# A change to a kernel

A Trainium2 kernel in Tile. Each change is traced through the code before it is run; then its result is given, and at the end why.

## The inputs

From the reference program:

~~~python
D_MODEL = 1024
BATCH = 1
SEQ = 1024
DEPTH = 1
A_HEADS = D_MODEL // 128
A_HEAD_DIM = 64
A_WIDTH = A_HEADS * A_HEAD_DIM
A_PATTERNS = ((128, 1), (512, 4), (2048, 16))
BLK = 128
NEG = -1e30
B_HEADS = D_MODEL // 256
B_EXPAND = 128
B_HEAD_V = 128
B_WIDTH_K = B_HEADS * B_EXPAND
B_WIDTH = B_HEADS * B_HEAD_V
B_CHUNK = 64
FFN_HIDDEN = ((8 * D_MODEL // 3 + 255) // 256) * 256
PLE_DIM = 256
EPS = 1e-6
IN_SIZES = (A_WIDTH, A_WIDTH, A_WIDTH,
            B_WIDTH_K, B_WIDTH_K, B_WIDTH, B_WIDTH,
            D_MODEL, D_MODEL)
IN_TOTAL = sum(IN_SIZES)
IN_SPLITS = [int(s) for s in np.cumsum(IN_SIZES)[:-1]]
kernel_name = "hybrid_dilated_attn_hgrn2_gated_merge"
_first_inputs = setup_inputs
_narrow_inputs = setup_inputs
_drawn_inputs = setup_inputs
def setup_inputs(seed: int = 0) -> dict:
    key = jax.random.key(seed)
    ks = jax.random.split(key, 20)
    nrm = lambda k, shape, fan_in: jax.random.normal(k, shape, jnp.float32) * (fan_in ** -0.5)
    gain = lambda k, shape: 1.0 + 0.01 * jax.random.normal(k, shape, jnp.float32)
    return {
        "x": jax.random.normal(ks[0], (BATCH, SEQ, D_MODEL), jnp.float32),
        "p": jax.random.normal(ks[1], (DEPTH, BATCH, SEQ, PLE_DIM), jnp.float32),
        "norm_mix": gain(ks[2], (DEPTH, D_MODEL)),
        "w_in": nrm(ks[3], (DEPTH, D_MODEL, IN_TOTAL), D_MODEL),
        "hg_lb": 0.1 * jax.random.normal(ks[4], (DEPTH + 1, B_WIDTH_K), jnp.float32),
        "hg_norm": gain(ks[5], (DEPTH, B_HEAD_V)),
        "w_a_up": nrm(ks[6], (DEPTH, A_WIDTH, D_MODEL), A_WIDTH),
        "w_b_up": nrm(ks[7], (DEPTH, B_WIDTH, D_MODEL), B_WIDTH),
        "w_out": nrm(ks[8], (DEPTH, D_MODEL, D_MODEL), D_MODEL),
        "norm_ffn": gain(ks[9], (DEPTH, D_MODEL)),
        "w_gu": nrm(ks[10], (DEPTH, D_MODEL, 2 * FFN_HIDDEN), D_MODEL),
        "w_down": nrm(ks[11], (DEPTH, FFN_HIDDEN, D_MODEL), FFN_HIDDEN),
        "norm_ple": gain(ks[12], (DEPTH, D_MODEL)),
        "w_pe": nrm(ks[13], (DEPTH, PLE_DIM, D_MODEL), PLE_DIM),
        "w_pg": nrm(ks[14], (DEPTH, D_MODEL, D_MODEL), D_MODEL),
        "norm_final": gain(ks[15], (D_MODEL,)),
    }
def setup_inputs(seed=0):
    import zlib
    import numpy as np
    out = dict(_first_inputs(seed))
    spreads = {}
    factors = {}
    for name, (base, spread) in spreads.items():
        noise = np.random.default_rng([zlib.crc32(name.encode()), seed]).standard_normal(out[name].shape)
        drawn = base * np.exp(spread * noise) if base else spread * noise
        out[name] = __import__('jax').numpy.asarray(drawn.astype(out[name].dtype))
    for name, factor in factors.items():
        out[name] = (out[name] * factor).astype(out[name].dtype)
    return out
def setup_inputs(seed=0):
    out = dict(_narrow_inputs(seed))
    wider = {'norm_mix': 8.82, 'hg_norm': 12.0, 'norm_ffn': 9.75, 'norm_ple': 12.0, 'norm_final': 6.44}
    for name, times in wider.items():
        mean = out[name].mean()
        out[name] = (mean + times * (out[name] - mean)).astype(out[name].dtype)
    return out
def setup_inputs(seed=0):
    import zlib
    import numpy as np
    out = dict(_drawn_inputs(seed))
    spreads = {}
    factors = {'norm_ple': 3.035}
    for name, (base, spread) in spreads.items():
        noise = np.random.default_rng([zlib.crc32(name.encode()), seed]).standard_normal(out[name].shape)
        drawn = base * np.exp(spread * noise) if base else spread * noise
        out[name] = __import__('jax').numpy.asarray(drawn.astype(out[name].dtype))
    for name, factor in factors.items():
        out[name] = (out[name] * factor).astype(out[name].dtype)
    return out
~~~

## The kernel

This version passes the check below. Parts that the changes do not touch are left out, as marked.

~~~python
import math
from collections import deque
from contextlib import ExitStack
import numpy as np
import concourse.bass as bass
import concourse.tile as tile
from concourse import mybir
from concourse._compat import with_exitstack
F32 = mybir.dt.float32
F32R = mybir.dt.float32r
U8 = mybir.dt.uint8
AF = mybir.ActivationFunctionType
ALU = mybir.AluOpType
PSUM = bass.MemoryType.PSUM
DRAM = bass.MemoryType.DRAM
P = 128
S = 1024
D = 1024
KD = D // P
NTOK = S // P
AW = 512
NPAIR = 4
HB = 4
FH = 2816
NF = FH // P
GROUPS = (8, 7, 7)
WARM = 12
FILL_A, SCALE_A = (2, 2, 2, 0), (1.2, 1.2, 1.2, 1.2)
FILL_B, SCALE_B = (2, 0, 2, 8), (2.5, 2.5, 2.5, 2.5)
EPS = 1e-6
LEVELS = (64, 32, 16, 8, 4, 2, 1)
V_MIX, V_FFN, V_PLE, V_FIN, V_LB0, V_LB1, V_HGN = 0, 8, 16, 24, 32, 36, 40
NVEC = 41
class Ring:
    count = 0
    def __init__(self, pool, tags):
        self.pool, self.tags, self.n = pool, list(tags), 0
    def next(self, shape, dtype, name):
        tag = self.tags[self.n % len(self.tags)]
        self.n += 1
        Ring.count += 1
        return self.pool.tile(list(shape), dtype, tag=tag, name=f"{name}_{Ring.count}")
class Filler:
    def __init__(self):
        self.queue, self.credit = deque(), 0.0
    def add(self, gen):
        self.queue.append(gen)
        return gen
    def step(self):
        gen = self.queue[0]
        try:
            return next(gen)
        except StopIteration:
            self.queue.popleft()
            return 0.0
    def run(self, us):
        self.credit += us
        while self.queue and self.credit > 0:
            self.credit -= self.step()
        if not self.queue:
            self.credit = 0.0
    def finish(self, gen=None):
        while self.queue if gen is None else gen in self.queue:
            self.step()
    def along(self, chain, scale):
        for us in chain:
            self.run(us * scale)
def drain(gen):
    for _ in gen:
        pass
@with_exitstack
def block_kernel(ctx: ExitStack, tc: tile.TileContext, a: dict, out: bass.AP):
    nc = tc.nc
    pe, dve, act, pool = nc.tensor, nc.vector, nc.scalar, nc.gpsimd
    cp = ctx.enter_context(tc.tile_pool(name="cp", bufs=1))
    sm = ctx.enter_context(tc.tile_pool(name="sm", bufs=8))
    sb = ctx.enter_context(tc.tile_pool(name="sb", bufs=1))
    ps = ctx.enter_context(tc.tile_pool(name="ps", bufs=1, space=PSUM))
    dr = ctx.enter_context(tc.tile_pool(name="dr", bufs=1, space=DRAM))
    def ring(ids):
        return Ring(sb, [f"s{i}" for i in ids])
    def half_ring(ids):
        return Ring(sb, [f"h{i}" for i in ids])
    def pring(*tags):
        return Ring(ps, tags)
    ident = cp.tile([P, P], F32, name="ident")
    ones = cp.tile([P, P], F32, name="ones")
    lmask = cp.tile([P, len(LEVELS), P // 2], U8, name="lmask")
    vec = cp.tile([P, NVEC], F32, name="vec")
    eps = cp.tile([P, 1], F32, name="eps")
    dve.memset(ones, 1.0)
    dve.memset(eps, EPS)
    def f32(t):
        return t.bitcast(F32)
    RAW, HI, LO = ring(range(0, 3)), ring(range(3, 6)), ring(range(6, 9))
    def weight(src, shape, hi_ring=None, lo_ring=None):
        raw = RAW.next(shape, F32, "wr")
        nc.sync.dma_start(raw, src)
        hi = (hi_ring or HI).next(shape, F32R, "wh")
        lo = (lo_ring or LO).next(shape, F32R, "wl")
        pool.tensor_scalar(hi, raw, 1.0, 0.0, ALU.mult, ALU.add)
        dve.tensor_sub(lo, raw, f32(hi))
        return hi, lo
    def weight_parts(src, shape):
        raw, hi, lo = RAW.next(shape, F32, "wr"), HI.next(shape, F32R, "wh"), LO.next(shape, F32R, "wl")
        def part(j):
            ks = slice(4 * j, 4 * j + 4)
            nc.sync.dma_start(raw[:, ks], src[:, ks])
            pool.tensor_scalar(hi[:, ks], raw[:, ks], 1.0, 0.0, ALU.mult, ALU.add)
            dve.tensor_sub(lo[:, ks], raw[:, ks], f32(hi)[:, ks])
        return (hi, lo), part
    def gemm_steps(dst, w, x, c0, n, ks):
        hi, lo = w
        for k in ks:
            xh, xl = x[k]
            pe.matmul(dst, hi[:, k, :], xh[:, c0 : c0 + n], start=(k == ks[0]), stop=False)
            pe.matmul(dst, hi[:, k, :], xl[:, c0 : c0 + n], start=False, stop=False)
            pe.matmul(dst, lo[:, k, :], xh[:, c0 : c0 + n], start=False, stop=(k == ks[-1]))
            yield 3 * 0.214 * n / 512
    def gemm(*args):
        drain(gemm_steps(*args))
    def newton(y, acc, tmp):
        dve.tensor_mul(tmp, y, y)
        dve.scalar_tensor_tensor(tmp, tmp, -0.5, acc, op0=ALU.mult, op1=ALU.mult)
        dve.scalar_tensor_tensor(y, tmp, 1.5, y, op0=ALU.add, op1=ALU.mult)
    def rstd_rep(dst, sq, bank, inv, t1, t2, first=True):
        pe.matmul(bank, ones, sq, start=first, stop=True)
        act.activation(dst, bank, AF.Abs_reciprocal_sqrt, bias=eps, scale=inv)
        act.activation(t1, bank, AF.Identity, bias=eps, scale=inv)
        newton(dst, t1, t2)
    def split_gain(src, gcol, hi, lo):
        act.activation(hi, src, AF.Identity, scale=vec[:, gcol : gcol + 1])
        dve.scalar_tensor_tensor(lo, src, vec[:, gcol : gcol + 1], f32(hi), op0=ALU.mult, op1=ALU.subtract)
    H = ring(range(9, 25))
    SQ = ring([48])
    MS = pring("pt0", "pt1")
    TMP = ring([37, 38])
    w_q0, part_q = weight_parts(a["w_in"][0], [P, KD, P])
    w_k0, part_k = weight_parts(a["w_in"][1], [P, KD, P])
    XR, SQT = ring(range(25, 33)), ring(range(33, 37))
    halves = [slice(0, 512), slice(512, 1024)]
    xg = []
    sqs = SQ.next([P, S], F32, "sqs")
    nc.scalar.dma_start(vec, a["vec"])
    scratch = cp.tile([P, 1], F32, name="scratch")
    act.activation(scratch, eps, AF.Square)
    warm = MS.next([P, 512], F32, "warm")
    for _ in range(WARM):
        pe.matmul(warm[:, :P], ones, ones, start=True, stop=True)
    for k in range(KD):
        xr = XR.next([P, S], F32, "xr")
        h, l = H.next([P, S], F32R, "xh"), H.next([P, S], F32R, "xl")
        for c, cs in enumerate(halves if k == 0 else [slice(0, S)]):
            nc.sync.dma_start(xr[:, cs], a["xT"][k][:, cs])
            if k == 0 and c == 0:
                part_q(0)
            split_gain(xr[:, cs], V_MIX + k, h[:, cs], l[:, cs])
        xg.append((h, l))
        if k in (0, 1, 2):
            (lambda: part_k(0), lambda: part_q(1), lambda: part_k(1))[k]()
        if k == 0:
            act.activation(sqs, xr, AF.Square)
        else:
            sq = SQT.next([P, S], F32, "sq")
            act.activation(sq, xr, AF.Square)
            (pool if k % 2 else dve).tensor_add(sqs, sqs, sq)
    nc.sync.dma_start(ident, a["ident"])
    lm = ring([45]).next([P, len(LEVELS), P // 2], F32, "lm")
    nc.sync.dma_start(lm, a["lmask"])
    dve.tensor_copy(lmask, lm)
    NB = ring([47]).next([P, S], F32, "nb")
    nc.sync.dma_start(NB, a["nb"])
    RS = ring([46])
    rs = RS.next([P, S], F32, "rs")
    t1, t2 = TMP.next([P, S], F32, "t"), TMP.next([P, S], F32, "t")
    for c in range(2):
        cs = slice(c * 512, c * 512 + 512)
# ... lines 178 to 181 left out
    rn = cp.tile([P, NTOK], F32, name="rn")
    rna = cp.tile([P, NTOK], F32, name="rna")
    rnb = cp.tile([P, NTOK], F32, name="rnb")
# ... lines 185 to 187 left out
    MM = pring("b0", "b1", "b2", "sp", "ov")
    QK, VR, PR, PT = ring(range(25, 37)), ring(range(37, 41)), ring(range(41, 45)), ring([45, 48])
    EV, OT = half_ring([0, 1, 2]), half_ring([3])
    ya_dram = dr.tile([NPAIR, P, S], F32, name="ya_dram")
    yb_dram = dr.tile([HB, P, S], F32, name="yb_dram")
    sg_dram = dr.tile([16, P, S], F32, name="sg_dram")
    def proj_chunk(dst, w, c, scale=None):
        cs = slice(c * 512, c * 512 + 512)
        b = MM.next([P, 512], F32, "mm")
        yield from gemm_steps(b, w, xg, c * 512, 512, range(KD))
        if scale is None:
            dve.tensor_mul(dst, b, rs[:, cs])
        else:
            dve.scalar_tensor_tensor(dst, b, scale, rs[:, cs], op0=ALU.mult, op1=ALU.mult)
    def qk_gemm(p, res, wq=None, wk=None):
        halves = [(slice(64 * h, 64 * h + 64), slice(64 - 64 * h, 128 - 64 * h)) for h in range(2)]
        wq = wq or weight(a["w_in"][2 * p], [P, KD, P])
# ... lines 205 to 224 left out
    def nat_gemm(b, wts, t):
        ts_ = slice(t * P, (t + 1) * P)
        for k in range(KD):
            hi, lo = wts[k // 4]
            xh, xl = xg[k]
            pe.matmul(b, xh[:, ts_], hi[:, k % 4, :], start=(k == 0), stop=False)
            pe.matmul(b, xh[:, ts_], lo[:, k % 4, :], start=False, stop=False)
            pe.matmul(b, xl[:, ts_], hi[:, k % 4, :], start=False, stop=(k == KD - 1))
            yield 3 * 0.107
# ... lines 234 to 247 left out
    def gate_gemm(j):
        w = weight(a["w_in"][20 + j], [P, KD, P])
        for c in range(2):
            ev = EV.next([P, 512], F32, "gt")
            yield from proj_chunk(ev, w, c)
            nc.sync.dma_start(sg_dram[(j % 2) * 8 + j // 2][:, c * 512 : c * 512 + 512], ev)
    SEG = {1: (256,), 2: (256,), 3: (384,), 4: (512,), 5: (512, 256), 6: (512, 256), 7: (512, 384), 8: (512, 512)}
    def attend(p, h, qk, vs):
# ... lines 256 to 258 left out
        for g in range(2):
            rows = []
            for i in range(4 * g, 4 * g + 4):
                n = (i + 1) * P
                sp = ps.tile([P, S], F32, tag="sp", name=f"sp{p}{h}{i}")
# ... lines 264 to 270 left out
                m = sm.tile([P, 1], F32, tag="m", name="m")
                den = sm.tile([P, 1], F32, tag="den", name="den")
                rd = sm.tile([P, 1], F32, tag="rd", name="rd")
# ... lines 274 to 283 left out
            ov = ps.tile([P, 512], F32, tag="ov", name=f"ov{p}{h}{g}")
            nj = 4 * g + 4
            def pv(j, c0, pth):
                lv = vs[j // 2][:, j % 2, hh].rearrange("p a d -> p (a d)")
                pe.matmul(ov[:, c0:], lv, pth[:, 0, c0:], start=(j == 0), stop=False)
                pe.matmul(ov[:, c0:], lv, pth[:, 1, c0:], start=False, stop=(j == nj - 1))
            behind = None
            for j in range(nj):
                i0 = max(0, j - 4 * g)
                pt = ps.tile([P, 512], F32, tag=f"pt{j % 2}", name=f"pt{p}{h}{g}{j}")
# ... lines 294 to 309 left out
    HP = pring("sp", "pt0", "pt1", "ov")
    VN = ring(range(25, 29))
    FR, QR, GR, KR = ring([29, 30]), ring([31, 32]), ring([33, 34]), ring([35, 47])
    ER, AR = ring([38, 39, 40]), ring([41])
    QE, KE, KN, ST = ring([42]), ring([43]), ring([44]), ring([45])
    N1, N2, N3 = ring([48]), ring([36]), ring([37])
    lb, oml = cp.tile([P, HB], F32, name="lb"), cp.tile([P, HB], F32, name="oml")
    e0, e1 = cp.tile([P, HB], F32, name="e0"), cp.tile([P, HB], F32, name="e1")
# ... lines 318 to 327 left out
    def ib_gemm(half, vn):
        wts = [weight(a["w_ib"][half, j], [P, 4, 256]) for j in range(2)]
        vn += [VN.next([P, 4, 256], F32, "vn") for _ in range(2)]
        for t in range(NTOK):
            b = MM.next([P, 512], F32, "mm")[:, :256]
            yield from nat_gemm(b, wts, t)
            act.activation(vn[t // 4][:, t % 4, :], b, AF.Identity, scale=rn[:, t : t + 1])
# ... lines 335 to 357 left out
    def hg_head(hd, b, k, q, g, vn):
        v0 = (hd % 2) * P
        vch = lambda c: vn[c // 4][:, c % 4, v0 : v0 + P]
        b3 = b.rearrange("p (n t) -> p n t", n=NTOK)
        A = AR.next([P, NTOK, P], F32, "A")
# ... lines 363 to 372 left out
        def halves_of_blocks(hl):
            view = lambda t: t.rearrange("p (n two h) -> p n two h", two=2, h=hl)
            e = ER.next([P, S], F32, "e")
            ev, bv, kv, qv = view(e), view(b), view(k), view(q)
            ref = bv[:, :, 0, hl - 1 : hl].to_broadcast([P, S // (2 * hl), hl])
            dve.tensor_sub(ev[:, :, 0, :], ref, bv[:, :, 0, :])
            pool.tensor_sub(ev[:, :, 1, :], bv[:, :, 1, :], ref)
            act.activation(e, e, AF.Exp)
            dve.tensor_mul(ev[:, :, 0, :], ev[:, :, 0, :], kv[:, :, 0, :])
            pool.tensor_mul(ev[:, :, 1, :], ev[:, :, 1, :], qv[:, :, 1, :])
            return e
        ahead = [halves_of_blocks(hl) for hl in LEVELS[:2]]
        for l, hl in enumerate(LEVELS):
            e = ahead.pop(0)
            if l + 2 < len(LEVELS):
                ahead.append(halves_of_blocks(LEVELS[l + 2]))
            gp = HP.next([P, 512], F32, "g")
            right = e.rearrange("p (c n two h) -> p c n two h", c=NTOK, two=2, h=hl)[:, :, :, 1, :]
            for c in range(NTOK):
                pe.matmul(gp[:, c * 64 : c * 64 + 64], e[:, c * P : (c + 1) * P], right[:, c], start=True, stop=True)
            dve.copy_predicated(
                A.rearrange("p c (n two h) -> p c n two h", two=2, h=hl)[:, :, :, 1, :],
# ... lines 395 to 398 left out
        eb = sm.tile([P, NTOK], F32, tag="eb", name="eb")
        act.activation(eb, b3[:, :, P - 1], AF.Exp)
        ke = KE.next([P, S], F32, "ke")
        ke3 = ke.rearrange("p (n t) -> p n t", n=NTOK)
        pool.tensor_sub(ke3, b3[:, :, P - 1 : P].to_broadcast([P, NTOK, P]), b3)
        act.activation(ke, ke, AF.Exp)
        pool.tensor_mul(ke, ke, k)
# ... lines 406 to 411 left out
        for c in range(2):
            n = 4 if c == 0 else 3
            tp = HP.next([P, 512], F32, "g")
            for j in range(n):
                cs = slice((4 * c + j) * P, (4 * c + j + 1) * P)
                pe.transpose(tp[:, j * P : (j + 1) * P], ke[:, cs], ident)
            act.copy(kn[:, c * 512 : c * 512 + n * P], tp[:, : n * P])
            yield 1.0
        for c in range(2):
            n = 4 if c == 0 else 3
            dp = HP.next([P, 512], F32, "g")
            for j in range(n):
                ch = 4 * c + j
                cs = slice(ch * P, (ch + 1) * P)
                pe.matmul(dp[:, j * P : (j + 1) * P], kn[:, cs], vch(ch), start=True, stop=True)
                if ch == 0:
                    dve.tensor_copy(st[:, 1, :], dp[:, :P])
                else:
                    dve.scalar_tensor_tensor(
                        st[:, ch + 1, :], st[:, ch, :], eb[:, ch : ch + 1], dp[:, j * P : (j + 1) * P],
# ... lines 432 to 436 left out
        for c in range(2):
            op = HP.next([P, 512], F32, "g")
            for j in range(4):
                ch = 4 * c + j
                cs = slice(ch * P, (ch + 1) * P)
                pe.matmul(op[:, j * P : (j + 1) * P], vch(ch), A[:, ch, :], start=True, stop=(ch == 0))
                if ch:
                    pe.matmul(op[:, j * P : (j + 1) * P], st[:, ch, :], qe[:, cs], start=False, stop=True)
            cs = slice(c * 512, c * 512 + 512)
            act.activation(t1[:, cs], op, AF.Square)
# ... lines 447 to 451 left out
            )
        nc.sync.dma_start(yb_dram[hd], g)
    fill = Filler()
    gates = iter(range(16))
    def add_gates(n):
        for _, j in zip(range(n), gates):
            fill.add(gate_gemm(j))
    qk, vs = [], []
    drain(qk_gemm(0, qk, w_q0, w_k0))
    MM = pring("b0", "b1", "b2")
    drain(v_gemm(0, vs))
    for p in range(NPAIR):
        qk_next, vs_next, need = [], vs, None
        if p + 1 < NPAIR:
            need = fill.add(qk_gemm(p + 1, qk_next))
        else:
            hg0 = {}
            need = fill.add(hg_proj(0, hg0))
# ... lines 470 to 478 left out
    for hd in range(HB):
        hg_next, need = {}, None
        if hd + 1 < HB:
            need = fill.add(hg_proj(hd + 1, hg_next))
# ... lines 483 to 488 left out
    MM = pring("b0", "b1", "b2", "sp", "pt0", "pt1", "ov")
    def mm():
        return MM.next([P, 512], F32, "mm")
    def split(src, hr, lr):
        h, l = hr.next([P, S], F32R, "h"), lr.next([P, S], F32R, "l")
        act.copy(h, src)
        dve.tensor_sub(l, src, f32(h))
        return h, l
    YH, YW, SG = ring(range(25, 41)), ring([41, 42, 43, 44]), ring([45, 46, 47, 48])
    yx = []
    for j in range(8):
        yr = YW.next([P, S], F32, "yr")
        nc.sync.dma_start(yr, ya_dram[j] if j < 4 else yb_dram[j - 4])
        yx.append(split(yr, YH, YH))
    MH = ring(range(9, 25))
    mx = []
    for d in range(KD):
        w = weight(a["w_up"][d], [P, KD, P])
        sa, sb_ = SG.next([P, S], F32, "sa"), SG.next([P, S], F32, "sb")
        nc.sync.dma_start(sa, sg_dram[d])
        nc.sync.dma_start(sb_, sg_dram[8 + d])
        act.activation(sa, sa, AF.Sigmoid)
        act.activation(sb_, sb_, AF.Sigmoid)
        for c in range(2):
            cs = slice(c * 512, c * 512 + 512)
            for sg, k0 in ((sa, 0), (sb_, 4)):
                b = mm()
                gemm(b, w, yx, c * 512, 512, range(k0, k0 + 4))
                dve.tensor_mul(sg[:, cs], b, sg[:, cs])
        pool.tensor_add(sa, sa, sb_)
        mx.append(split(sa, MH, MH))
    x1_dram = dr.tile([KD, P, S], F32, name="x1_dram")
    act_dram = dr.tile([NF, P, S], F32, name="act_dram")
    def pair(r, name):
        return [r.next([P, 512], F32, name) for _ in range(2)]
    def square(d, c, x, sums, sq_ring, eng):
        if d == 0:
            act.activation(sums[c], x, AF.Square)
        else:
            sq = sq_ring.next([P, 512], F32, "sq")
            act.activation(sq, x, AF.Square)
            eng.tensor_add(sums[c], sums[c], sq)
    def token_scale(rs, sums, tmps):
        for c in range(2):
            rstd_rep(rs[c], sums[c], mm(), 1.0 / D, tmps[0], tmps[1])
    def block(slots, src):
        t = slots.next([P, 2, 512], F32R, "B")
        act.copy(t[:, 0], src)
        dve.tensor_sub(t[:, 1], src, f32(t)[:, 0])
        return t
    SUMS, RS2 = half_ring([0, 1]), half_ring([2, 3])
    XS, XG = ring([25, 26]), ring(range(27, 35))
    R11, RT1, R21 = ring(range(35, 39)), ring(range(39, 43)), ring(range(43, 47))
    RT2, RT3, RT4, R22 = (ring(range(9 + 4 * j, 13 + 4 * j)) for j in range(4))
    TT = ring([47, 48])
    sums = pair(SUMS, "sums")
    c0, c1 = halves
    xs, B11, T1, B21 = [], [], [], []
    for d in range(KD):
        x = XS.next([P, S], F32, "x1")
        nc.sync.dma_start(x, a["xT"][d])
        w = weight(a["w_out"][d], [P, KD, P])
        for cs in halves:
            b = mm()
            gemm(b, w, mx, cs.start, 512, range(KD))
            dve.tensor_add(x[:, cs], b, x[:, cs])
        nc.sync.dma_start(x1_dram[d], x)
        g = XG.next([P, S], F32, "xg")
        xs.append(g)
        for c, cs in enumerate(halves):
            act.activation(g[:, cs], x[:, cs], AF.Identity, scale=vec[:, V_FFN + d : V_FFN + d + 1])
        if d < 4:
            B11.append(block(R11, g[:, c0]))
            t = TT.next([P, 512], F32, "tt")
            pool.tensor_sub(t, g[:, c1], g[:, c0])
            T1.append(block(RT1, t))
        else:
            B21.append(block(R21, g[:, c0]))
        for c, cs in enumerate(halves):
            square(d, c, x[:, cs], sums, RS2, pool)
    T2, T3, T4, B22 = [], [], [], []
    TT = ring([25, 26])
    for j in range(4):
        t = TT.next([P, 2, 512], F32, "tt")
        lo_, hi_ = xs[j], xs[4 + j]
        dve.tensor_sub(t[:, 0], hi_[:, c1], lo_[:, c1])
        T3.append(block(RT3, t[:, 0]))
        pool.tensor_add(t[:, 1], t[:, 0], lo_[:, c0])
        T2.append(block(RT2, t[:, 1]))
        dve.tensor_sub(t[:, 0], hi_[:, c0], t[:, 1])
        T4.append(block(RT4, t[:, 0]))
        B22.append(block(R22, hi_[:, c1]))
    QU, SF = ring([3, 4, 5, 6, 7, 8, 25, 26]), ring([47, 48])
    T = ring(range(27, 35))
    UB = (pring("b0", "b1", "b2", "ov"), pring("pt0", "pt1", "sp"))
    rs = None
    def quarter(src):
        q = QU.next([P, 2, 4, P], F32R, "q")
        act.copy(q[:, 0], src)
        dve.tensor_sub(q[:, 1], src, f32(q)[:, 0])
        return q
    def product(dst, q, right, more=False):
        for k in range(4):
            bh, bl = right[k][:, 0], right[k][:, 1]
            pe.matmul(dst, q[:, 0, k], bh, start=not more and k == 0, stop=False, skip_group_check=more)
            pe.matmul(dst, q[:, 0, k], bl, start=False, stop=False, skip_group_check=more)
            pe.matmul(dst, q[:, 1, k], bh, start=False, stop=k == 3, skip_group_check=more)
    def half_tile(name):
        return T.next([P, 512], F32, name)
    for ft in range(NF):
        w0, w1 = RAW.next([P, KD, P], F32, "wg"), RAW.next([P, KD, P], F32, "wu")
        nc.sync.dma_start(w0, a["w_gu"][2 * ft])
        nc.sync.dma_start(w1, a["w_gu"][2 * ft + 1])
        a11, a12, a21, a22 = w0[:, :4], w0[:, 4:], w1[:, :4], w1[:, 4:]
        s12, s34 = SF.next([P, 2, 4, P], F32, "s12"), SF.next([P, 2, 4, P], F32, "s34")
        pool.tensor_add(s12[:, 0], a21, a22)
        pool.tensor_sub(s12[:, 1], s12[:, 0], a11)
        pool.tensor_sub(s34[:, 0], a11, a21)
        pool.tensor_sub(s34[:, 1], a12, s12[:, 1])
        if ft % 2 == 0:
            b1, b2, b3, b4 = (UB[0].next([P, 512], F32, "u") for _ in range(4))
        else:
            b1, b2 = (UB[1].next([P, 512], F32, "u") for _ in range(2))
            b34 = UB[1].next([P, 2, 512], F32, "u")
            b3, b4 = b34[:, 0], b34[:, 1]
        product(b1, quarter(a11), B11)
        product(b4, quarter(s12[:, 0]), T1)
        m1 = half_tile("m1")
        act.copy(m1, b1)
        product(b1, quarter(a12), B21, True)
        product(b2, quarter(s12[:, 1]), T2)
        u2, u3 = half_tile("u2"), half_tile("u3")
        dve.tensor_add(u2, b2, m1)
        product(b3, quarter(s34[:, 0]), T3)
        if rs is None:
            rs = pair(RS2, "rs")
            token_scale(rs, sums, [half_tile("t") for _ in range(2)])
        gs, us = T.next([P, S], F32, "gs"), T.next([P, S], F32, "us")
        dve.tensor_mul(gs[:, c0], b1, rs[0])
        act.activation(gs[:, c0], gs[:, c0], AF.Silu)
        dve.tensor_add(u3, b3, u2)
        dve.tensor_add(us[:, c1], b4, u3)
        product(b3, quarter(a22), T4, True)
        product(b4, quarter(s34[:, 1]), B22, True)
        dve.tensor_add(us[:, c0], b3, u2)
        dve.tensor_add(gs[:, c1], b4, u2)
        pool.tensor_mul(us[:, c1], us[:, c1], rs[1])
        pool.tensor_mul(gs[:, c1], gs[:, c1], rs[1])
        act.activation(gs[:, c1], gs[:, c1], AF.Silu)
        pool.tensor_mul(us[:, c0], us[:, c0], rs[0])
        dve.tensor_mul(us[:, c0], us[:, c0], gs[:, c0])
        dve.tensor_mul(us[:, c1], us[:, c1], gs[:, c1])
        nc.sync.dma_start(act_dram[ft], us)
    ACS = list(range(35, 47)) + list(range(9, 25))
    AC, AR, XA = ring(ACS), ring([27, 28, 29, 30]), ring([31, 32, 33, 34, 25, 26, 47, 48])
    X3 = ring(ACS[16:] + ACS[:2] + [29, 30])
    SQ = ring([27, 28])
    xa, x3 = [], []
    def load_act(ft):
        r = AR.next([P, S], F32, "ar")
        nc.sync.dma_start(r, act_dram[ft])
        return split(r, AC, AC)
    f0 = 0
    for gi, G in enumerate(GROUPS):
        ac = [load_act(ft) for ft in range(f0, f0 + G)]
        f0 += G
        last = f0 == NF
        if last:
            sums = pair(SUMS, "sums")
        for d in range(KD):
            if gi == 0:
                x = XA.next([P, S], F32, "xa")
                nc.sync.dma_start(x, x1_dram[d])
                xa.append(x)
            w = weight(a[f"w_dn{gi}"][d], [P, G, P])
            for cs in halves:
                b = mm()
                gemm(b, w, ac, cs.start, 512, range(G))
                dve.tensor_add(xa[d][:, cs], b, xa[d][:, cs])
            if last:
                h, l = X3.next([P, S], F32R, "xh"), X3.next([P, S], F32R, "xl")
                for c, cs in enumerate(halves):
                    split_gain(xa[d][:, cs], V_PLE + d, h[:, cs], l[:, cs])
                    square(d, c, xa[d][:, cs], sums, SQ, pool)
                x3.append((h, l))
    L = ACS[2:16]
    PX, PW = ring(L[0:4]), ring(L[4:8])
    WH, WL = ring([3, 4, 5, L[8]]), ring([6, 7, 8, L[9]])
    RF, T4 = ring(L[10:12]), ring([27, 28] + L[12:14])
    px = []
    for k in range(2):
        pr = RAW.next([P, S], F32, "pr")
        nc.sync.dma_start(pr, a["pT"][k])
        px.append(split(pr, PX, PX))
    wpe = [weight(a["w_pe"][j], [P, 2, 512], PW, PW) for j in range(2)]
    rs = None
    sumf, rf = RF.next([P, S], F32, "sumf"), RF.next([P, S], F32, "rf")
    def ple(d, w, c0, n):
        nonlocal rs
        cs = slice(c0, c0 + n)
        b = mm()[:, :n]
        gemm(b, w, x3, c0, n, range(KD))
        if rs is None:
            rs = pair(RS2, "rs3")
            token_scale(rs, sums, [T4.next([P, 512], F32, "t") for _ in range(2)])
        hi, lo = wpe[d // 4]
        o = (d % 4) * P
        b2 = mm()[:, :n]
        gemm(b2, (hi[:, :, o : o + P], lo[:, :, o : o + P]), px, c0, n, range(2))
        t = T4.next([P, 512], F32, "t")[:, :n]
        dve.tensor_mul(t, b, rs[c0 // 512][:, c0 % 512 : c0 % 512 + n])
        act.activation(t, t, AF.Sigmoid)
        dve.tensor_mul(t, b2, t)
        x = xa[d][:, cs]
        dve.tensor_add(x, x, t)
        if d == 0:
            act.activation(sumf[:, cs], x, AF.Square)
        else:
            act.activation(t, x, AF.Square)
            if d < KD - 1:
                pool.tensor_add(sumf[:, cs], sumf[:, cs], t)
        act.activation(x, x, AF.Identity, scale=vec[:, V_FIN + d : V_FIN + d + 1])
        return t
    OS = ring(ACS[16:18])
    later = []
    def finish(c0, n, t, last):
        cs = slice(c0, c0 + n)
        t1, t2 = (T4.next([P, 512], F32, "t")[:, :n] for _ in range(2))
        b = mm()[:, :n]
        pe.matmul(b, ones, sumf[:, cs], start=True, stop=False)
        rstd_rep(rf[:, cs], t, b, 1.0 / D, t1, t2, first=False)
        if last:
            for j in range(2):
                o = OS.next([P, 4, n], F32, "o")
                for d in range(4):
                    (pool if d == 3 else dve).tensor_mul(o[:, d, :], xa[4 * j + d][:, cs], rf[:, cs])
                nc.sync.dma_start(out[4 * j : 4 * j + 4, :, cs].rearrange("d p t -> p d t"), o)
            return
        def scaled(d):
            x = xa[d][:, cs]
            (pool if d % 2 else dve).tensor_mul(x, x, rf[:, cs])
            nc.sync.dma_start(out[d][:, cs], x)
        later.extend((scaled, d) for d in range(KD))
    for d in range(4):
        w = weight(a["w_pg"][d], [P, KD, P], WH, WL)
        for cs in halves:
            ple(d, w, cs.start, 512)
    wpg = [weight(a["w_pg"][d], [P, KD, P], WH, WL) for d in range(4, KD)]
    T4 = ring([27, 28] + L[12:14] + [L[4], L[5], 0, 1, 2])
    for c0, n in ((0, 512), (512, 256), (768, 256)):
        for d in range(4, KD):
            t = ple(d, wpg[d - 4], c0, n)
            for f, j in later[:2]:
                f(j)
            del later[:2]
        finish(c0, n, t, c0 == 768)
def _consts():
    r = np.arange(P)[:, None]
    col = np.arange(S)[None, :]
    off = (NTOK - 1 - col // P) * P + r - col % P
    m = ((off >= 0) & (off <= 128)).astype(np.int64)
    m += (off >= 0) & (off <= 512) & (off % 4 == 0)
    m += (off >= 0) & (off <= 2048) & (off % 16 == 0)
    nb = np.where(m > 0, -np.log(np.maximum(m, 1)), 1e30).astype(np.float32)
    s = np.arange(P)[:, None]
    lm = []
    for h in LEVELS:
        right = np.arange(P).reshape(-1, 2, h)[:, 1].reshape(1, -1)
        lm.append((s // (2 * h) == right // (2 * h)) & (s % (2 * h) < h))
    lm = np.stack(lm, 1)
    return nb, lm.astype(np.float32), np.eye(P, dtype=np.float32)
def _tiles(w):
    k, n = w.shape
    return np.ascontiguousarray(w.reshape(k // P, P, n // P, P).transpose(2, 1, 0, 3))
def _strips(w):
    return np.ascontiguousarray(w.reshape(2, 4, P, 2, 256).transpose(3, 0, 2, 1, 4))
def _layout(i):
    i = {k: np.asarray(v) for k, v in i.items()}
# ... lines 767 to 769 left out
    order += [j for h in range(HB) for j in (16 + h, 24 + h, 12 + h)]
    order += [j for d in range(KD) for j in (28 + d, 36 + d)]
    gu = _tiles(i["w_gu"][0]).reshape(2, NF, P, KD, P).transpose(1, 0, 2, 3, 4).reshape(2 * NF, P, KD, P)
    cols = lambda v: v.reshape(-1, P).T
    nb, lm, ident = _consts()
    r = {
        "xT": i["x"][0].T.reshape(KD, P, S),
        "pT": i["p"][0, 0].T.reshape(2, P, S),
        "vec": np.concatenate(
# ... lines 779 to 785 left out
        "w_out": _tiles(i["w_out"][0]),
        "w_gu": gu,
        "w_pe": i["w_pe"][0].reshape(2, P, 2, 512).transpose(2, 1, 0, 3),
        "w_pg": _tiles(i["w_pg"][0]),
    }
    f0 = 0
    for gi, G in enumerate(GROUPS):
        r[f"w_dn{gi}"] = _tiles(i["w_down"][0][f0 * P : (f0 + G) * P])
        f0 += G
    return {k: np.ascontiguousarray(v) for k, v in r.items()}
def kernel(**inputs):
    import concourse.bacc as bacc
    from concourse.bass_utils import run_bass_kernel_spmd
    nc = bacc.Bacc("TRN2", target_bir_lowering=False, num_devices=1)
    arrays = _layout(inputs)
    args = {
        k: nc.dram_tensor(k, v.shape, mybir.dt.from_np(v.dtype), kind="ExternalInput").ap() for k, v in arrays.items()
    }
    o = nc.dram_tensor("outT", (KD, P, S), F32, kind="ExternalOutput").ap()
    with tile.TileContext(nc) as tc:
        block_kernel(tc, args, o)
    r = run_bass_kernel_spmd(nc, [arrays], core_ids=[0])
    y = np.asarray(r.results[0]["outT"]).reshape(D, S)
    return np.ascontiguousarray(y.T).reshape(1, S, D)
~~~

## The check

Each version is built for the chip and then run in the instruction-level simulator with its race detector on. The run must end, and the outputs must be finite and agree with the reference within bounds. A version can fail by a data race, a semaphore race, a deadlock, NaN or inf, wrong values, a read of memory that it has not written, or a refusal by the build. The simulator fills memory that was never written with NaN and refuses most reads of bytes that still belong to an earlier tile. Tile gives a tile its slot at its first write; tiles of one tag take their slots in the order in which the code first writes them, while other ready work may be reordered; a deadlock over slots is found when the kernel is built.

## Change 1, to the kernel above

~~~diff
--- before.py
+++ after.py
@@ -23,7 +23,8 @@
 HB = 4
 FH = 2816
 NF = FH // P
-GROUPS = (8, 7, 7)
+GROUPS = (4, 6, 6, 6)
+KORDER = (0, 4, 1, 5, 2, 6, 3, 7)
 WARM = 12
 FILL_A, SCALE_A = (2, 2, 2, 0), (1.2, 1.2, 1.2, 1.2)
 FILL_B, SCALE_B = (2, 0, 2, 8), (2.5, 2.5, 2.5, 2.5)
@@ -531,19 +532,37 @@
     def token_scale(rs, sums, tmps):
         for c in range(2):
             rstd_rep(rs[c], sums[c], mm(), 1.0 / D, tmps[0], tmps[1])
+    c0, c1 = halves
     def block(slots, src):
         t = slots.next([P, 2, 512], F32R, "B")
         act.copy(t[:, 0], src)
         dve.tensor_sub(t[:, 1], src, f32(t)[:, 0])
         return t
+    def right_b11(f, i, n, slots):
+        return block(slots, f[i][:, c0])
+    def right_t1(f, i, n, slots):
+        dve.tensor_sub(f[i][:, c0], f[i][:, c1], f[i][:, c0])
+        return block(slots, f[i][:, c0])
+    def right_t3(f, i, n, slots):
+        pool.tensor_sub(f[i][:, c1], f[i + n][:, c1], f[i][:, c1])
+        return block(slots, f[i][:, c1])
+    def right_b21(f, i, n, slots):
+        return block(slots, f[i + n][:, c0])
+    def right_b22(f, i, n, slots):
+        return block(slots, f[i + n][:, c1])
+    def right_t4(f, i, n, slots):
+        pool.tensor_sub(f[i + n][:, c1], f[i + n][:, c1], f[i][:, c0])
+        dve.tensor_sub(f[i + n][:, c0], f[i + n][:, c0], f[i + n][:, c1])
+        return block(slots, f[i + n][:, c0])
+    def right_t2(f, i, n, slots):
+        return block(slots, f[i + n][:, c1])
+    RIGHT = (right_b11, right_t1, right_t3, right_b21, right_b22, right_t4, right_t2)
+    RS = [list(range(35 + 4 * j, 39 + 4 * j)) for j in range(3)] + [list(range(9 + 4 * j, 13 + 4 * j)) for j in range(4)]
     SUMS, RS2 = half_ring([0, 1]), half_ring([2, 3])
     XS, XG = ring([25, 26]), ring(range(27, 35))
-    R11, RT1, R21 = ring(range(35, 39)), ring(range(39, 43)), ring(range(43, 47))
-    RT2, RT3, RT4, R22 = (ring(range(9 + 4 * j, 13 + 4 * j)) for j in range(4))
-    TT = ring([47, 48])
+    SLOTS = [ring(r) for r in RS]
     sums = pair(SUMS, "sums")
-    c0, c1 = halves
-    xs, B11, T1, B21 = [], [], [], []
+    xs, right = [], [[] for _ in RIGHT]
     for d in range(KD):
         x = XS.next([P, S], F32, "x1")
         nc.sync.dma_start(x, a["xT"][d])
@@ -557,124 +576,148 @@
         xs.append(g)
         for c, cs in enumerate(halves):
             act.activation(g[:, cs], x[:, cs], AF.Identity, scale=vec[:, V_FFN + d : V_FFN + d + 1])
-        if d < 4:
-            B11.append(block(R11, g[:, c0]))
-            t = TT.next([P, 512], F32, "tt")
-            pool.tensor_sub(t, g[:, c1], g[:, c0])
-            T1.append(block(RT1, t))
-        else:
-            B21.append(block(R21, g[:, c0]))
+        for j in (0, 1) if d < 4 else (2,):
+            right[j].append(RIGHT[j](xs, d % 4, 4, SLOTS[j]))
         for c, cs in enumerate(halves):
             square(d, c, x[:, cs], sums, RS2, pool)
-    T2, T3, T4, B22 = [], [], [], []
-    TT = ring([25, 26])
-    for j in range(4):
-        t = TT.next([P, 2, 512], F32, "tt")
-        lo_, hi_ = xs[j], xs[4 + j]
-        dve.tensor_sub(t[:, 0], hi_[:, c1], lo_[:, c1])
-        T3.append(block(RT3, t[:, 0]))
-        pool.tensor_add(t[:, 1], t[:, 0], lo_[:, c0])
-        T2.append(block(RT2, t[:, 1]))
-        dve.tensor_sub(t[:, 0], hi_[:, c0], t[:, 1])
-        T4.append(block(RT4, t[:, 0]))
-        B22.append(block(R22, hi_[:, c1]))
-    QU, SF = ring([3, 4, 5, 6, 7, 8, 25, 26]), ring([47, 48])
-    T = ring(range(27, 35))
+    for j in range(3, 7):
+        right[j] = [RIGHT[j](xs, i, 4, SLOTS[j]) for i in range(4)]
+    QU, SF, T = ring(range(3, 9)), ring([47, 48]), ring(range(29, 35))
     UB = (pring("b0", "b1", "b2", "ov"), pring("pt0", "pt1", "sp"))
-    rs = None
-    def quarter(src):
-        q = QU.next([P, 2, 4, P], F32R, "q")
+    units = 0
+    def product(dst, src, n, right, more=False):
+        q = QU.next([P, 2, n, P], F32R, "q")
         act.copy(q[:, 0], src)
         dve.tensor_sub(q[:, 1], src, f32(q)[:, 0])
-        return q
-    def product(dst, q, right, more=False):
-        for k in range(4):
+        for k in range(n):
             bh, bl = right[k][:, 0], right[k][:, 1]
             pe.matmul(dst, q[:, 0, k], bh, start=not more and k == 0, stop=False, skip_group_check=more)
             pe.matmul(dst, q[:, 0, k], bl, start=False, stop=False, skip_group_check=more)
-            pe.matmul(dst, q[:, 1, k], bh, start=False, stop=k == 3, skip_group_check=more)
-    def half_tile(name):
-        return T.next([P, 512], F32, name)
-    for ft in range(NF):
-        w0, w1 = RAW.next([P, KD, P], F32, "wg"), RAW.next([P, KD, P], F32, "wu")
-        nc.sync.dma_start(w0, a["w_gu"][2 * ft])
-        nc.sync.dma_start(w1, a["w_gu"][2 * ft + 1])
-        a11, a12, a21, a22 = w0[:, :4], w0[:, 4:], w1[:, :4], w1[:, 4:]
-        s12, s34 = SF.next([P, 2, 4, P], F32, "s12"), SF.next([P, 2, 4, P], F32, "s34")
-        pool.tensor_add(s12[:, 0], a21, a22)
-        pool.tensor_sub(s12[:, 1], s12[:, 0], a11)
-        pool.tensor_sub(s34[:, 0], a11, a21)
-        pool.tensor_sub(s34[:, 1], a12, s12[:, 1])
-        if ft % 2 == 0:
+            pe.matmul(dst, q[:, 1, k], bh, start=False, stop=k == n - 1, skip_group_check=more)
+    def unit(src0, src1, n, right, after=lambda j: None):
+        nonlocal units
+        w0, w1 = RAW.next([P, 2 * n, P], F32, "w0"), RAW.next([P, 2 * n, P], F32, "w1")
+        nc.sync.dma_start(w0, src0)
+        nc.sync.dma_start(w1, src1)
+        a11, a12, a21, a22 = w0[:, :n], w0[:, n:], w1[:, :n], w1[:, n:]
+        s12, s34 = SF.next([P, 2, n, P], F32, "s12"), SF.next([P, 2, n, P], F32, "s34")
+        s1, s2, s3, s4 = s12[:, 0], s12[:, 1], s34[:, 0], s34[:, 1]
+        pool.tensor_add(s1, a21, a22)
+        pool.tensor_sub(s3, a11, a21)
+        pool.tensor_sub(s2, s1, a11)
+        pool.tensor_sub(s4, a12, s2)
+        if units % 2 == 0:
             b1, b2, b3, b4 = (UB[0].next([P, 512], F32, "u") for _ in range(4))
         else:
             b1, b2 = (UB[1].next([P, 512], F32, "u") for _ in range(2))
             b34 = UB[1].next([P, 2, 512], F32, "u")
             b3, b4 = b34[:, 0], b34[:, 1]
-        product(b1, quarter(a11), B11)
-        product(b4, quarter(s12[:, 0]), T1)
-        m1 = half_tile("m1")
+        units += 1
+        m, v = T.next([P, 2, 512], F32, "m"), T.next([P, 2, 512], F32, "v")
+        m1, m5, m7, u = m[:, 0], m[:, 1], v[:, 0], v[:, 1]
+        product(b1, a11, n, right[0])
+        after(0)
         act.copy(m1, b1)
-        product(b1, quarter(a12), B21, True)
-        product(b2, quarter(s12[:, 1]), T2)
-        u2, u3 = half_tile("u2"), half_tile("u3")
-        dve.tensor_add(u2, b2, m1)
-        product(b3, quarter(s34[:, 0]), T3)
+        product(b4, s1, n, right[1])
+        after(1)
+        act.copy(m5, b4)
+        product(b3, s3, n, right[2])
+        after(2)
+        act.copy(m7, b3)
+        pool.tensor_add(m5, m5, m7)
+        product(b1, a12, n, right[3], True)
+        after(3)
+        product(b4, s4, n, right[4], True)
+        after(4)
+        product(b3, a22, n, right[5], True)
+        after(5)
+        product(b2, s2, n, right[6])
+        after(6)
+        dve.tensor_add(u, b2, m1)
+        return b1, b4, b3, m5, u
+    AS = ring([25, 26, 27, 28])
+    staged, f_next = [], 0
+    def stage(G):
+        nonlocal staged, f_next
+        staged = []
+        for ft in range(f_next, f_next + G):
+            t = AS.next([P, S], F32, "as")
+            nc.sync.dma_start(t, act_dram[ft])
+            staged.append(t)
+        f_next += G
+    SLOTS = [ring(r[:3]) for r in RS]
+    right_next = [None] * 7
+    def produce(j):
+        n = len(staged) // 2
+        right_next[j] = [RIGHT[j](staged, i, n, SLOTS[j]) for i in range(n)]
+    rs = None
+    for ft in range(NF):
+        if ft == NF - 1:
+            stage(GROUPS[0])
+        b11, b12, b21, m57, u = unit(
+            a["w_gu"][2 * ft], a["w_gu"][2 * ft + 1], 4, right, produce if ft == NF - 1 else lambda j: None
+        )
         if rs is None:
             rs = pair(RS2, "rs")
-            token_scale(rs, sums, [half_tile("t") for _ in range(2)])
+            token_scale(rs, sums, [T.next([P, 512], F32, "t") for _ in range(2)])
         gs, us = T.next([P, S], F32, "gs"), T.next([P, S], F32, "us")
-        dve.tensor_mul(gs[:, c0], b1, rs[0])
+        dve.tensor_mul(gs[:, c0], b11, rs[0])
         act.activation(gs[:, c0], gs[:, c0], AF.Silu)
-        dve.tensor_add(u3, b3, u2)
-        dve.tensor_add(us[:, c1], b4, u3)
-        product(b3, quarter(a22), T4, True)
-        product(b4, quarter(s34[:, 1]), B22, True)
-        dve.tensor_add(us[:, c0], b3, u2)
-        dve.tensor_add(gs[:, c1], b4, u2)
-        pool.tensor_mul(us[:, c1], us[:, c1], rs[1])
+        dve.tensor_add(gs[:, c1], b12, u)
+        dve.tensor_add(us[:, c0], b21, u)
+        pool.tensor_add(us[:, c1], m57, u)
         pool.tensor_mul(gs[:, c1], gs[:, c1], rs[1])
         act.activation(gs[:, c1], gs[:, c1], AF.Silu)
         pool.tensor_mul(us[:, c0], us[:, c0], rs[0])
+        pool.tensor_mul(us[:, c1], us[:, c1], rs[1])
         dve.tensor_mul(us[:, c0], us[:, c0], gs[:, c0])
         dve.tensor_mul(us[:, c1], us[:, c1], gs[:, c1])
         nc.sync.dma_start(act_dram[ft], us)
-    ACS = list(range(35, 47)) + list(range(9, 25))
-    AC, AR, XA = ring(ACS), ring([27, 28, 29, 30]), ring([31, 32, 33, 34, 25, 26, 47, 48])
-    X3 = ring(ACS[16:] + ACS[:2] + [29, 30])
-    SQ = ring([27, 28])
-    xa, x3 = [], []
-    def load_act(ft):
-        r = AR.next([P, S], F32, "ar")
-        nc.sync.dma_start(r, act_dram[ft])
-        return split(r, AC, AC)
-    f0 = 0
+    T = ring([29, 30, 31])
+    XA = ring([RS[0][3], RS[1][3], RS[2][3], RS[3][3], RS[4][3], RS[5][3], 34, RS[6][3]])
+    X3 = ring([25, 26, 27, 28, 32, 33] + RS[0][:3] + RS[1][:3] + RS[2][:3] + RS[3][:1])
+    AS = ring([25, 26, 27, 28, 32, 33])
+    xa, x3 = {}, {}
+    def left(i):
+        h, l = X3.next([P, S], F32R, "xh"), X3.next([P, S], F32R, "xl")
+        for c, cs in enumerate(halves):
+            split_gain(xa[i][:, cs], V_PLE + i, h[:, cs], l[:, cs])
+            square(i, c, xa[i][:, cs], sums, RS2, pool)
+        x3[i] = (h, l)
+    def follow(j):
+        for i in ((5,), (2, 6))[j] if j < 2 else ():
+            left(i)
     for gi, G in enumerate(GROUPS):
-        ac = [load_act(ft) for ft in range(f0, f0 + G)]
-        f0 += G
-        last = f0 == NF
+        right, right_next = right_next, [None] * 7
+        last = gi == len(GROUPS) - 1
         if last:
             sums = pair(SUMS, "sums")
-        for d in range(KD):
+        else:
+            stage(GROUPS[gi + 1])
+        for d in range(4):
             if gi == 0:
-                x = XA.next([P, S], F32, "xa")
-                nc.sync.dma_start(x, x1_dram[d])
-                xa.append(x)
-            w = weight(a[f"w_dn{gi}"][d], [P, G, P])
-            for cs in halves:
-                b = mm()
-                gemm(b, w, ac, cs.start, 512, range(G))
-                dve.tensor_add(xa[d][:, cs], b, xa[d][:, cs])
-            if last:
-                h, l = X3.next([P, S], F32R, "xh"), X3.next([P, S], F32R, "xl")
-                for c, cs in enumerate(halves):
-                    split_gain(xa[d][:, cs], V_PLE + d, h[:, cs], l[:, cs])
-                    square(d, c, xa[d][:, cs], sums, SQ, pool)
-                x3.append((h, l))
-    L = ACS[2:16]
-    PX, PW = ring(L[0:4]), ring(L[4:8])
-    WH, WL = ring([3, 4, 5, L[8]]), ring([6, 7, 8, L[9]])
-    RF, T4 = ring(L[10:12]), ring([27, 28] + L[12:14])
+                for i in (d, d + 4):
+                    xa[i] = XA.next([P, S], F32, "xa")
+                    nc.sync.dma_start(xa[i], x1_dram[i])
+            x, y = xa[d], xa[d + 4]
+            w = a[f"w_dn{gi}"]
+            after = lambda j: None
+            if d == 3:
+                after = follow if last else produce
+            b11, b12, b21, m57, u = unit(w[d], w[d + 4], G // 2, right, after)
+            pool.tensor_add(y[:, c1], y[:, c1], m57)
+            dve.tensor_add(x[:, c0], b11, x[:, c0])
+            pool.tensor_add(x[:, c1], x[:, c1], u)
+            pool.tensor_add(y[:, c0], y[:, c0], u)
+            dve.tensor_add(x[:, c1], b12, x[:, c1])
+            dve.tensor_add(y[:, c0], b21, y[:, c0])
+            dve.tensor_add(y[:, c1], y[:, c1], u)
+            if last and d != 2:
+                for i in ((0, 4), (1,), (), (3, 7))[d]:
+                    left(i)
+    PX, PW = ring([10, 11, 13, 14]), ring([15, 17, 18, 19])
+    WH, WL = ring([3, 4, 5, 47]), ring([6, 7, 8, 48])
+    RF, T4 = ring([21, 22]), ring([29, 30, 31, 23])
     px = []
     for k in range(2):
         pr = RAW.next([P, S], F32, "pr")
@@ -687,7 +730,7 @@
         nonlocal rs
         cs = slice(c0, c0 + n)
         b = mm()[:, :n]
-        gemm(b, w, x3, c0, n, range(KD))
+        gemm(b, w, x3, c0, n, KORDER)
         if rs is None:
             rs = pair(RS2, "rs3")
             token_scale(rs, sums, [T4.next([P, 512], F32, "t") for _ in range(2)])
@@ -709,7 +752,7 @@
                 pool.tensor_add(sumf[:, cs], sumf[:, cs], t)
         act.activation(x, x, AF.Identity, scale=vec[:, V_FIN + d : V_FIN + d + 1])
         return t
-    OS = ring(ACS[16:18])
+    OS = ring([25, 26])
     later = []
     def finish(c0, n, t, last):
         cs = slice(c0, c0 + n)
@@ -734,7 +777,7 @@
         for cs in halves:
             ple(d, w, cs.start, 512)
     wpg = [weight(a["w_pg"][d], [P, KD, P], WH, WL) for d in range(4, KD)]
-    T4 = ring([27, 28] + L[12:14] + [L[4], L[5], 0, 1, 2])
+    T4 = ring([29, 30, 31, 23, 15, 17, 0, 1, 2])
     for c0, n in ((0, 512), (512, 256), (768, 256)):
         for d in range(4, KD):
             t = ple(d, wpg[d - 4], c0, n)
~~~

### Trace

1. Hunks in order.
 - `GROUPS = (4, 6, 6, 6)` and `KORDER` change the `w_dn{gi}` shapes and the contraction order in `ple`.
 - New `right_*` builders rewrite `f[i]` in place. `RS` becomes a list of seven 4-slot groups: 35-38, 39-42, 43-46, 9-12, 13-16, 17-20, 21-24.
 - `unit`/`product` replace the old FFN body. QU is 3-8, SF 47-48, T 29-34, PSUM tags UB[0] and UB[1].
 - `stage`/`produce` load `act_dram` into AS (25-28, later also 32, 33) and fill `SLOTS = r[:3]`.
 - The down projection uses `unit` on output tiles d and d+4. XA and X3 get new tags; `left` and `follow` are new.
 - The tail gets new tags for PX, PW, WH, WL, RF, T4 and OS.

2. Do the in-place right factors give the old values?
 - Order is b11, t1, t3, b21, b22, t4, t2.
 - b11 reads B11. t1 sets f[i] c0 = B12-B11, after B11 has been split.
 - t3 sets f[i] c1 = B22-B12; t1 has already read B12.
 - b21 and b22 read f[i+n] untouched.
 - t4 sets f[i+n] c1 = B22-T1 = B22-B12+B11, the old T2, then c0 = B21-T2, the old T4. t2 reads c1.
 - All equal the old definitions. In the first pass j=2 runs at d=4..7 with i=d-4 and needs `xs[d]`, appended just before. Closed.

3. Does `unit` recombine correctly?
 - m1=A11·B11, m5=S1·T1, m7=S3·T3. Then b1+=A12·B21, b4+=S4·B22, b3+=A22·T4, b2=S2·T2 and u=b2+m1.
 - C11=b1, C12=b4+u, C21=b3+u, C22=m5+m7+u.
 - The old C22 was b4+b3+b2+m1 before the second products. The copies m5 and m7 are emitted before those products, so the values agree.
 - In FFN, gs gets C11 and C12, us gets C21 and C22. In down, x=xa[d] gets C11 and C12, and y gets C21 and m57+u. No term is missing.

4. Are the PSUM flags sound?
 - `start=not more and k == 0` clears its own bank. b1..b4 are on b0, b1, b2, ov, or on pt0, pt1 and the two banks of sp (`[P, 2, 512]` is 4 KiB).
 - The Trainium skill's PSUM page says first_mm clears the whole 2 KiB bank of the written quadrants. Each group has a bank alone, so the bits of b1, b4 and b3 survive until their second products. Closed.

5. Engine legality.
 - `pool.tensor_add(m5, m5, m7)`, `pool.tensor_add(us[:, c1], m57, u)` and the pool adds on x and y use only SBUF tiles (m and v come from T).
 - Every PSUM reader is `act` or `dve`, and each DVE add has at most one PSUM input. GpSimd never touches PSUM. Closed.

6. Could `token_scale` at ft=0 deadlock over banks?
 - MM draws so far: up 8·2·2=32, out 8·2=16, total 48. 48 mod 7 = 6 gives "ov", and the next gives "b0".
 - b12 is on ov and b11 on b0, both unread. The matmul into ov needs b12's last reader, `dve.tensor_add(gs[:, c1], b12, u)`. That line needs b12 and u only, with no rs, so it is ready and can run ahead.
 - Then rs[0] is made, `dve.tensor_mul(gs[:, c0], b11, rs[0])` frees b0, and c=1 follows.
 - gs gets its slot at whichever write comes first; the two halves do not overlap. Before the change the tags were the same (ov for b4, b0 for b1), and there b4's second product also came after `token_scale`; now it comes before. The chain has no back edge.

7. T slots.
 - ft0: m29 v30 t31 t32 gs33 us34. ft1: 29-32. ft2: 33, 34, 29, 30. ft3: 31-34. The period is 3, and ft21 matches ft3.
 - A reused slot's tile is at least one full unit old in code and all its readers are emitted. In down, T has 3 slots for two tiles per unit; u is consumed before the next unit. Closed.

8. Staging.
 - ft=21: `stage(4)` loads act_dram[0..3] into 25-28, stored at ft 0..3. QU no longer uses 25 and 26, and T no longer uses 27 and 28.
 - gi=0 stages 4..9, gi=1 10..15, gi=2 16..21. `f_next` is 4, 10, 16, 22. act_dram[21] is stored before gi=0 stages.
 - Slots 32 and 33 held v and gs of ft21, whose readers are emitted. `stage` reads `AS` at call time, so the new six-slot ring is used.
 - At gi=1 the staged tiles of gi=0 were read by `produce` at d=3. Closed.

9. Right slots.
 - `produce(j)` runs in `after(j)`, emitted after the last matmul reading right[j].
 - For j=0: ft21 old tiles are 35-38; new n=2 takes 35, 36; gi=0 d=3 n=3 takes 37, 35, 36. Slot 37 is free, and 35, 36 were read by product 0 of that unit.
 - The later rounds repeat with three tiles. `right, right_next = right_next, [None] * 7` swaps before use. At gi=3 nothing is produced and nothing later reads it.

10. XA: xa0 38, xa4 42, xa1 46, xa5 12, xa2 16, xa6 20, xa3 34, xa7 24. Does any other live ring hit these? T has 29-31, AS 25-28/32/33, SLOTS only the first three of each group, QU 3-8. Slot 34 held us of ft21, released by its store, which precedes on the sync queue. No clash.

11. X3 in the last group.
 - left(0), left(4): 25-28; left(1): 32, 33. Staged tiles there were last read in gi=2.
 - At d=3, follow(0): left(5) takes 35, 36 after product 0. follow(1): left(2) takes 37, 39 and left(6) 40, 41, after product 1. Then left(3) takes 43, 44 and left(7) 45, 9 after all products.
 - xa5 is final after unit 1, xa2 and xa6 after unit 2. All eight indices appear once, and index 0 comes first, so `square`'s d==0 write initialises sums. Its sq tiles use h2/h3, whose rs tiles had their last read at ft21. Closed.

12. Weight layout: `_layout` loops over GROUPS, giving w_dn0 [8,128,4,128] and three [8,128,6,128], and 4+18=22 row tiles. `unit` loads `[P, 2n, P]` with n=G//2, matching. The largest tiles stay at 4 KiB per partition, and no tag outside the existing s/h set appears.

13. Tail.
 - `gemm(..., KORDER)`: start at k=0, stop at k=7, and x3 has all keys.
 - PX 10, 11, 13, 14; PW 15, 17, 18, 19; WH 47; WL 48; RF 21, 22; T4 29, 30, 31, 23. None overlaps X3 (which includes 9) or XA (12, 16, 20, 24).
 - The last T4 reuses 15 and 17, the tiles of wpe[0], read only for d<4. OS 25, 26 held x3[0] and is written in the final `finish`, after all gemms.
 - MM in `ple`: draw 50 is b1, then token_scale takes b2 and sp. The unread b sits elsewhere, so no wait cycle forms.

14. Names: `quarter`, `half_tile`, `L` and `ACS` have no printed users left. `units`, `staged` and `f_next` are declared nonlocal. `c0` is rebound by the final loop only after the last `right_*` call.

15. Numerics: down now forms sums of a few fp32 terms, each split hi/lo as in the up part. The contraction is at most 768 rows, so rounding growth is small.

16. Weighing: no fault found. The riskiest new access is the refill of right slots inside a running `unit`, closed by `after(j)` following product j. Next is the ov wait at ft=0, closed by the rs-free reader of b12. The forecast is a pass.

Verdict before the run: it passes the check (chance of passing: 88 in 100).

### Result

The version passed the check.

## Why change 1 passed

A near version deadlocked:

~~~text
DeadlockException: Deadlock detected!
Tile wr_1723_12554 (needed by I-12555, InstDMACopy from kernel.py::99) is waiting for a slot of tag 's1' of pool 'sb' (bufs=1); all of that tag's slots are held by pr_1714_12536.
Tile h_1715_12538 (needed by I-12540, InstTensorCopy from kernel.py::495) is waiting for a slot of tag 's9' of pool 'sb' (bufs=1); all of that tag's slots are held by xl_1711_12525.
Tile wh_1780_12942 (needed by I-12944, InstTensorScalarPtr from kernel.py::102) is waiting for a slot of tag 's47' of pool 'sb' (bufs=1); all of that tag's slots are held by wh_1762_12838.
[cut]
~~~

From that version to this one (the hunks that bear on the fault; 3 others are left out):

~~~diff
--- before.py
+++ after.py
@@ -701,14 +713,10 @@
             dve.tensor_add(y[:, c0], b21, y[:, c0])
             dve.tensor_add(y[:, c1], y[:, c1], u)
-            if last:
-                for i in (d, d + 4):
-                    h, l = X3.next([P, S], F32R, "xh"), X3.next([P, S], F32R, "xl")
-                    for c, cs in enumerate(halves):
-                        split_gain(xa[i][:, cs], V_PLE + i, h[:, cs], l[:, cs])
-                        square(i, c, xa[i][:, cs], sums, RS2, pool)
-                    x3[i] = (h, l)
-    PX, PW = ring([9, 10, 11, 13]), ring([14, 15, 17, 18])
+            if last and d != 2:
+                for i in ((0, 4), (1,), (), (3, 7))[d]:
+                    left(i)
+    PX, PW = ring([10, 11, 13, 14]), ring([15, 17, 18, 19])
     WH, WL = ring([3, 4, 5, 47]), ring([6, 7, 8, 48])
-    RF, T4 = ring([22, 23]), ring([29, 30, 31, 19])
+    RF, T4 = ring([21, 22]), ring([29, 30, 31, 23])
     px = []
     for k in range(2):
~~~

The tightest place is the tail's scratch against the split left factors.

`X3` has 6+3+3+3+1 = 16 slots for 16 tiles, and its last slot is s9 (`RS[3][:1]`). The low half of `x3[7]` therefore sits in s9. It stays there until the last `ple` call, because every `gemm(b, w, x3, c0, n, KORDER)` reads it. Each `ple` also reads `px`, so no `px` tile may need an `X3` slot. `PX, PW = ring([10, 11, 13, 14]), ring([15, 17, 18, 19])` keeps them apart.

The near version had `PX` on `ring([9, 10, 11, 13])`. Its message names the cycle: `h_1715_12538` waits for 's9', held by `xl_1711_12525`. The names fit: the last `xl`, two squares, `pr_1714`, then `h_1715`. That `h` is the first `px` split. It waits for all `ple` gemms to end, while even the first `ple` call needs it for its second gemm.

`pr_1714` cannot be freed before it is split, so `wr_1723` waits on 's1'. The 's47' wait of `wh_1780` on `wh_1762` is likely downstream.

The rule comes from the code and the stated slot discipline. Moving `left` earlier, through `follow`, is not shown to matter: the near version had already placed `xl_1711`.

On a chip. No chip run of this version is shown, and a pass in the simulator leaves that open.

The trace in hindsight. The forecast was right. 

Step 13 decided it: "None overlaps X3 (which includes 9) or XA", which recounts correctly against the final rings and is exactly what the near version broke. Step 11 supplied the needed fact that `left(7)` takes 45 and 9. Step 16 named the refill of right slots and the ov wait as the riskiest places and did not rank the tail slots, where the near version deadlocked. The pass settles the doubts on slot and bank waits in steps 6, 9 and 13 as far as the build goes. No step rested on left-out lines.

To carry over. When a change repacks single-slot tags between phases, list the slots of every tile that stays live through the next phase, down to the last draw of its ring. Check that no operand this phase needs in its first step is assigned to one of them.
